# A change to a kernel

A Trainium2 kernel in Tile. Each change is traced through the code before it is run; then its result is given, and at the end why.

## The inputs

From the reference program:

~~~python
D_MODEL = 1024
BATCH = 1
SEQ = 512
DEPTH = 2
BLOCK = 128
EPS = 1e-6
HEAD_DIM = 64
SB_HEADS = 8
SW_HEADS = 8
SW_KV_HEADS = 2
SW_GROUP = SW_HEADS // SW_KV_HEADS
WINDOW = 128
SB_WIDTH = SB_HEADS * HEAD_DIM
SW_Q_WIDTH = SW_HEADS * HEAD_DIM
SW_KV_WIDTH = SW_KV_HEADS * HEAD_DIM
EVEN_SPLITS = [SB_WIDTH, SB_WIDTH, SB_WIDTH, SW_Q_WIDTH, SW_KV_WIDTH, SW_KV_WIDTH]
EVEN_IN_WIDTH = sum(EVEN_SPLITS)
EVEN_OUT_WIDTH = SB_WIDTH + SW_Q_WIDTH
REL_BUCKETS = 32
REL_MAX_DIST = 128
MLA_HEADS = 16
MLA_NOPE_DIM = 64
MLA_ROPE_DIM = 32
MLA_V_DIM = 64
MLA_Q_RANK = 384
MLA_KV_RANK = 256
MLA_DOWN_WIDTH = MLA_Q_RANK + MLA_KV_RANK + MLA_ROPE_DIM
ROPE_THETA = 10000.0
FFN_HIDDEN = -(-8 * D_MODEL // (3 * 256)) * 256
N_EVEN = (DEPTH + 1) // 2
N_ODD = DEPTH // 2
F32 = jnp.float32
DEPTH_2 = 1
MIX_DIM = D_MODEL
RWKV_HEADS = 8
RWKV_HEAD_DIM = 64
RWKV_DIM = RWKV_HEADS * RWKV_HEAD_DIM
LORA_W = 64
LORA_A = 64
LORA_G = 128
DIFF_HEADS = 4
DIFF_HEAD_DIM = 64
Q_BLOCK = 128
def setup_inputs(seed=0):
    out = dict(first_inputs(seed))
    for name, value in second_inputs(seed + 1).items():
        if name != "x":
            out[name + "_2"] = value
    return out
def setup_inputs(seed=0):
    import zlib
    import numpy as np
    out = dict(_drawn_inputs(seed))
    spreads = {}
    factors = {'even_sinks': 2.958,
     'mla_q_norm': 8.0,
     'mla_kv_norm': 7.014,
     'k_k_2': 8.0,
     'ln_x_b_2': 5.959,
     'lambda_q1_2': 4.301,
     'lambda_k1_2': 4.157,
     'lambda_q2_2': 5.789,
     'conv_b_2': 3.486}
    for name, (base, spread) in spreads.items():
        noise = np.random.default_rng([zlib.crc32(name.encode()), seed]).standard_normal(out[name].shape)
        drawn = base * np.exp(spread * noise) if base else spread * noise
        out[name] = __import__('jax').numpy.asarray(drawn.astype(out[name].dtype))
    for name, factor in factors.items():
        out[name] = (out[name] * factor).astype(out[name].dtype)
    return out
~~~

## The kernel

This version passes the check below. Parts that the changes do not touch are left out, as marked.

~~~python
import math
from contextlib import ExitStack
import numpy as np
import concourse.bass as bass
import concourse.tile as tile
from concourse import mybir
F32 = mybir.dt.float32
F32R = mybir.dt.float32r
I32 = mybir.dt.int32
AF = mybir.ActivationFunctionType
ALU = mybir.AluOpType
AX = mybir.AxisListType
# ... lines 13 to 15 left out
D = 1024
NT = 8
FF = 2816
NF = 22
# ... lines 20 to 30 left out
class Edge:
    def __init__(self, net):
        self.net, self.qs = net, [[], []]
        self.sums = net.pb[3].tile([128, S], F32, tag="p", name="sums")
# ... lines 35 to 45 left out
    def norm(self, i):
        net, nc, tt = self.net, self.net.nc, slice(2 * i, 2 * i + 2)
        n = len(self.qs[i])
        for j, q in enumerate(self.qs[i]):
            for t in (2 * i, 2 * i + 1):
                nc.tensor.matmul(self.sums[:, t:t + 1], q[:, t * 128:t * 128 + 128], net.ones[:, 0:1],
                                 start=j == 0 and t == 2 * i, stop=j == n - 1, skip_group_check=True)
        v = net.sm.tile([128, 2], F32, tag="v4", name="v4", bufs=4)
        nc.vector.tensor_scalar(out=v, in0=self.sums[:, tt], scalar1=1.0 / D, scalar2=1e-6, op0=ALU.mult, op1=ALU.add)
        col = net.rsqrt(v, [128, 2], "r4", EDGE)
        nc.vector.tensor_tensor(out=self.dg[:, tt, :], in0=net.ident.unsqueeze(1).to_broadcast([128, 2, 128]),
                                in1=col.unsqueeze(2).to_broadcast([128, 2, 128]), op=ALU.mult)
    def spread(self, i):
        nc = self.net.nc
        ps = self.sums[:, 256:512]
        nc.tensor.matmul(ps, self.net.ones, self.dg[:, 2 * i:2 * i + 2, :].rearrange("p a b -> p (a b)"), start=True, stop=True)
        nc.scalar.copy(out=self.r[:, HALVES[i]], in_=ps)
class Net:
    def __init__(self, tc, A, stack, dbg=None):
# ... lines 65 to 69 left out
        self.xp = stack.enter_context(tc.tile_pool(name="xp", bufs=1))
        self.sm = stack.enter_context(tc.tile_pool(name="sm", bufs=2))
        self.wk = stack.enter_context(tc.tile_pool(name="wk", bufs=2))
# ... lines 73 to 82 left out
    def gap(self, stack, name, at, to, side="left"):
        n = (to - at) % 128 // 4
        if n:
            p_ = stack.enter_context(self.tc.tile_pool(name=name, bufs=1, side=side))
# ... lines 87 to 98 left out
    def trig(self):
        nc = self.nc
        pos = self.xp.tile([128, S], I32, tag="xh0", name="posi")
# ... lines 102 to 108 left out
        v.tensor_scalar(out=a, in0=a, scalar1=self.col("freq"), scalar2=None, op0=ALU.mult)
# ... lines 110 to 120 left out
        v.tensor_scalar(out=n, in0=n, scalar1=self.col("rot_b"), scalar2=self.col("rot_c"), op0=ALU.mult, op1=ALU.add)
        yield
        v.scalar_tensor_tensor(out=a, in0=a, scalar=self.col("rot_a"), in1=n, op0=ALU.mult, op1=ALU.add)
# ... lines 124 to 127 left out
    def col(self, name, k=0, n=1):
        o = CV[name] + k
        return self.cv[:, o:o + n]
# ... lines 131 to 133 left out
    def pool(self, stack, name, bufs=1, space=None):
        kw = {"reuse_waits": "tile"} if space is None else {"space": space}
        return stack.enter_context(self.tc.tile_pool(name=name, bufs=bufs, **kw))
    def chunk(self, ap, eng=None, raw=None, parts=None):
# ... lines 138 to 141 left out
        hi, lo = parts or [self.wp.tile([128, 1024], F32R, tag=n_, name=n_, bufs=2) for n_ in ("whi", "wlo")]
# ... lines 143 to 202 left out
    def bcast(self, psp, col, name, tag="r"):
        nc = self.nc
        dg = self.sm.tile([128, 4, 128], F32, tag="dg", name="dg", bufs=1)
        nc.vector.tensor_tensor(out=dg, in0=self.ident.unsqueeze(1).to_broadcast([128, 4, 128]),
                                in1=col.unsqueeze(2).to_broadcast([128, 4, 128]), op=ALU.mult)
# ... lines 208 to 215 left out
    def rms(self, psp, dim, eps, name, tag="r"):
# ... lines 217 to 222 left out
        col = self.rsqrt(v, [128, 4], "r4", FAST[0])
        return col, self.bcast(psp, col, name, tag)
    def xsplit(self, gname, tag="x"):
        xh = [self.xp.tile([128, S], F32R, tag=f"{tag}h{k}", name=f"xh{k}") for k in range(NT)]
        xl = [self.xp.tile([128, S], F32R, tag=f"{tag}l{k}", name=f"xl{k}") for k in range(NT)]
        for k in range(NT):
            self.prep(k, self.x[k], self.col(gname, k), xh[k], xl[k])
        return xh, xl
    def even_attn(self):
        nc, A = self.nc, self.A
        with ExitStack() as st:
# ... lines 234 to 246 left out
            col, rbc = self.rms(pa, D, 1e-6, "rbc", "a")
            va = pp.tile([128, 4, 512], F32, name="va")
            vb = pp.tile([128, 4, 128], F32, name="vb")
            pss = [p_.tile([128, S], F32, tag=n_, name="psv") for p_, n_ in ((pz, "s"), (pz, "s"), (pz, "s"), (pg, "g"))]
            self.dense_tok(pss, [A["w_va"][c] for c in range(4)], 512, xh, xl, self.early)
            for t in range(4):
                nc.scalar.activation(out=va[:, t, :], in_=pss[t], func=AF.Copy, scale=col[:, t:t + 1])
# ... lines 254 to 266 left out
            def keys(wap, pool, tag):
# ... lines 268 to 276 left out
            def qk(p):
                q = queries(A["w_qka"][2 * p], 0.125, "a")
                return list(zip(q, keys(A["w_qka"][2 * p + 1], w2, "a")))
# ... lines 280 to 297 left out
            nc.vector.tensor_scalar(out=self.nsink, in0=self.col("sink", 0, 8), scalar1=-1.0, scalar2=None, op0=ALU.mult)
            x = qk(0)
            sb_pair(0, x)
            kb = keys(A["w_kb"][0], pp, "b")
# ... lines 302 to 311 left out
            xs, ys, late = {}, {0: y}, [read]
            for o_ in ORD.split():
# ... lines 314 to 316 left out
                elif o_[0] == "q":
                    ys[p] = queries(A["w_qb"][p], -0.125, "b")
                elif o_[0] == "b":
                    sb_pair(p, xs[p], o_[2:])
                else:
                    if late:
                        late.pop()(self.mark)
# ... lines 324 to 329 left out
    def sb_head(self, qk, tri, v, po, pz, w2):
# ... lines 331 to 333 left out
        (qq, ql), (kk, kh) = qk
        later = []
        for kb in (3, 2, 1, 0):
# ... lines 337 to 340 left out
            mm(z, kh[:, c], ql[:, kb * 128:], start=False, stop=True, skip_group_check=True)
# ... lines 342 to 344 left out
            if kb == 2:
                self.mark = at.ins
# ... lines 347 to 362 left out
            for o, n2, parts2, ones2 in later:
                for part in parts2:
                    mm(z[:, n - n2:n], ones2, part, start=False, stop=True, skip_group_check=True)
            later.append((kb, n, parts, ws[1]))
# ... lines 367 to 372 left out
    def sw_bias(self, pp, w2, pa):
# ... lines 374 to 391 left out
        def read(mark):
            with self.tc.issue_after(mark):
                nc.scalar.dma_start(out=bias, in_=dv[:, :, 0:256])
        return bias, read
    def sw_head(self, h, q, k, vb, o, bias, pa, pb, w2):
# ... lines 397 to 413 left out
        nc.scalar.activation(out=st[:, 8:12], in_=st[:, 0:4], func=AF.Exp, bias=self.col("sink", h))
# ... lines 415 to 434 left out
    def project_out(self, banks, w, oh, ol, cut):
        v_, g_ = self.nc.vector, self.nc.gpsimd
# ... lines 437 to 443 left out
        with right, self.tc.tile_pool(name="po", bufs=1, side="right") as pw, self.tc.manual_schedule(engines={mybir.EngineType.PE}):
            n, ws, jobs = 1024 - 128 * cut, [], []
# ... lines 446 to 449 left out
            for i, c in enumerate(HALVES):
                for m in range(8):
                    p_, n_ = banks[(8 * i + m) % len(banks)]
                    ps = p_.tile([128, S], F32, tag=n_, name="pso")[:, 0:256]
                    if not i:
                        ws.append([pw.tile([128, n], F32R, name=f"w{j}{m}") for j in "hl"])
                        self.chunk(self.A[w][m][:, cut * 128:], g_ if m in PJL else None, None, ws[m])
                    jobs.append((m, ps))
# ... lines 458 to 460 left out
                    for m_, ps in jobs:
# ... lines 462 to 464 left out
                    jobs = []
# ... lines 466 to 470 left out
    def mla_attn(self):
        nc, A = self.nc, self.A
        with ExitStack() as st:
# ... lines 474 to 478 left out
            col, rbc = self.rms(pr, D, 1e-6, "rbc")
# ... lines 480 to 487 left out
            kh, kl = [[[pp.tile([128, S], F32R, name=f"k{n}{e}{i}") for i in range(2)] for e in range(2)] for n in "hl"]
            tab = [pp.tile([128, S], F32, name=f"tab{e}") for e in range(2)]
            def down(m):
                p_, n_ = next(places)
                ps = p_.tile([128, S], F32, tag=n_, name="psd")
# ... lines 493 to 495 left out
            def latent(ms, base, gname, dim, name):
                for i, m in enumerate(ms):
# ... lines 498 to 500 left out
                    self.prep(i, c, self.col(gname, i), ch[base + i], cl[base + i])
# ... lines 502 to 526 left out
            for i in range(2):
                nc.scalar.copy(out=ke[0][i][64:128], in_=psr[64:128])
                nc.scalar.copy(out=ke[1][i][0:64], in_=psr[0:64])
                for e in range(2):
                    r = slice(64 - 64 * e, 128 - 64 * e)
                    self.split(kh[e][i][r], kl[e][i][r], ke[e][i][r], nc.gpsimd)
            oh, ol = [[self.xp.tile([128, S], F32R, tag=f"x{n}{k}", name=f"o{n}{k}") for k in range(8)] for n in "hl"]
            kw = None
            for p in range(8):
# ... lines 536 to 541 left out
                kt = [(ke[e][p % 2], kh[e][p % 2], kl[e][p % 2]) for e in range(2)]
# ... lines 543 to 628 left out
    def ffn(self, i, edge):
        nc, A = self.nc, self.A
        v_, s_ = nc.vector, nc.scalar
        wg, wd = A[f"w_gu{i}"], A[f"w_dn{i}"]
        NP = NF // 2
        ET = mybir.EngineType
        with ExitStack() as st:
# ... lines 636 to 638 left out
            pw = st.enter_context(self.tc.tile_pool(name="ffr", bufs=1, side="right"))
            pg = self.banks(*FFB[i])
            place = lambda n: pp.tile([128, 4, 256], F32R if n != "y" else F32, tag="a", name=n, bufs=8)
            own = [(pp, f"t{j}") for j in range(12)] + [(self.xp, f"x{n}{k}") for k in range(8) for n in "hl"]
            own = iter(own + own[8:12])
            two = lambda t: t.rearrange("p (a b) -> p a b", a=2)
            def piece():
                p_, tag = next(own)
# ... lines 647 to 649 left out
            def scaled(q):
                c = HALVES[q // 2]
                for k in range(4):
                    kk = k + 4 * (q % 2)
                    v_.scalar_tensor_tensor(out=y[q][:, k, :], in0=self.x[kk][:, c], scalar=self.col(f"ffn_norm{i}", kk),
# ... lines 655 to 659 left out
            def term(n, x, z):
                t[n] = place("y")
                v_.tensor_sub(out=t[n], in0=x(), in1=z())
                T[n] = self.parts4(t[n], piece)
# ... lines 664 to 666 left out
            def load(b, p, tag=None):
                if p < NP:
# ... lines 669 to 683 left out
            def later(n, fn):
                due.setdefault(now[0] + n, []).append(fn)
            def bank(name):
                return pg.tile([128, S], F32, name=name)
            def pre_c(p):
                sm[p] = pw.tile([128, 1024], F32, tag="s", name="s", bufs=1)
                v_.tensor_add(out=sm[p], in0=raw[2, p], in1=raw[3, p])
# ... lines 691 to 716 left out
            def gated(out, gate, up):
                s_.activation(out=out, in_=gate, func=AF.Silu)
                later(1, lambda: v_.tensor_tensor(out=out, in0=out, in1=up, op=ALU.mult))
            def hidden(p):
                if p < NP - 1:
                    done[p] = place("ah"), place("al")
                else:
                    done[p] = [pw.tile([128, 4, 256], F32R, tag=f"r{b}", name="a", bufs=2) for b in (2, 3)]
                h, l = done[p]
                s_.copy(out=h[:, 0, :], in_=hq[p])
                s_.copy(out=h[:, 1:4, :], in_=hr[p])
                v_.tensor_sub(out=l[:, 0, :], in0=hq[p], in1=f(h[:, 0, :]))
                v_.tensor_sub(out=l[:, 1:4, :], in0=hr[p], in1=f(h[:, 1:4, :]))
            def first(p):
                hq[p] = w2.tile([128, 256], F32, tag="hq", name="hq", bufs=3)
                gated(hq[p], p1[p][:, 0:256], p1[p][:, 256:512])
            def others(p):
                hr[p] = w2.tile([128, 3, 256], F32, tag="hr", name="hr", bufs=1)
                gated(hr[p], cs[p][:, :, 0, :], cs[p][:, :, 1, :])
            def each(n):
                if n == 0:
                    hq[0] = w2.tile([128, 256], F32, tag="hq", name="hq", bufs=3)
                elif 0 not in hr:
                    hr[0] = w2.tile([128, 3, 256], F32, tag="hr", name="hr", bufs=1)
                gated(hr[0][:, n - 1, :] if n else hq[0], quads[n][:, 0:256], quads[n][:, 256:512])
            def run(job, p):
                if job == "q":
                    _, n, q, start = p
                    if start:
                        quads[n] = bank("c")
                    mm(quads[n], (job, p), q, start)
# ... lines 748 to 754 stand in the diff
                    s1[p] = w2.tile([128, S], F32, tag="s1", name="s1", bufs=3)
                    s_.copy(out=s1[p], in_=p1[p])
                elif job == "b":
                    mm(p1[p], (job, p), "B21", False)
                    later(1, lambda: first(p))
                elif job == "c":
                    pb[p] = bank("pb")
                    mm(pb[p], (job, p), "T1", True)
                    m5[p] = self.sm.tile([128, S], F32, tag="rq", name="m5", bufs=1)
                    s_.copy(out=m5[p], in_=pb[p])
                    later(1, lambda: v_.tensor_tensor(out=m5[p], in0=m5[p], in1=s1[p], op=ALU.add))
                elif job == "d":
                    pa[p] = bank("pa")
                    mm(pa[p], (job, p), "T2", True)
                    u[p] = w2.tile([128, S], F32, tag="u", name="u", bufs=1)
                    v_.tensor_tensor(out=u[p], in0=s1[p], in1=pa[p], op=ALU.add)
                elif job == "e":
                    mm(pb[p], (job, p), "B22", False)
                    cs[p] = w2.tile([128, 3, 2, 256], F32, tag="c", name="c", bufs=1)
                    v_.tensor_tensor(out=cs[p][:, 0], in0=two(u[p]), in1=two(pb[p]), op=ALU.add)
                elif job == "f":
                    mm(pa[p], (job, p), "T3", False)
                    v_.tensor_tensor(out=cs[p][:, 2], in0=two(m5[p]), in1=two(pa[p]), op=ALU.add)
                elif job == "g":
                    mm(pa[p], (job, p), "T4", False)
                    v_.tensor_tensor(out=cs[p][:, 1], in0=two(s1[p]), in1=two(pa[p]), op=ALU.add)
                    if p < NP - 1:
                        later(1, lambda: others(p))
                        later(3, lambda: hidden(p))
                    else:
                        others(p)
                        later(2, lambda: hidden(p))
                else:
                    r, m, x0, x1 = p
                    ps = bank("pd")
                    wh, wl = ws.pop((job, p))
                    flat = lambda t, e: t[:, 2 * e:2 * e + 2, :].rearrange("p a b -> p (a b)")
                    for x in range(x0, x1):
                        for e in range(2):
                            c = slice(256 * (x - x0) + 128 * e, 256 * (x - x0) + 128 * e + 128)
                            self.mm3(ps, wh[:, c], wl[:, c], flat(done[x][0], e), flat(done[x][1], e),
                                     x == x0 and e == 0, x == x1 - 1 and e == 1)
                    v_.tensor_tensor(out=self.x[m], in0=self.x[m], in1=ps, op=ALU.add)
            q = lambda b, n, t, start: ("q", (b, n, t, start))
            jobs = [q("A11", 0, "B11", True), q("A21", 2, "B11", True), ("a", 1), ("a", 2),
                    q("A12", 0, "B21", False), q("A22", 2, "B21", False), ("b", 1), ("b", 2),
                    q("A11", 1, "B12", True), q("A21", 3, "B12", True), q("A12", 1, "B22", False), q("A22", 3, "B22", False)]
            rounds = [(r, min(r + ROUND, NP)) for r in range(0, NP, ROUND)]
# ... lines 803 to 809 stand in the diff
                    if j == "D":
                        jobs.append(next(D))
                    elif j != "G":
                        jobs.append((j, p))
                    elif p > 1:
                        jobs.append(("g", p - 1))
            jobs.append(("g", NP - 1))
            jobs += list(D)
            down, dq, nd = {}, [(n, j) for n, j in enumerate(jobs) if j[0] == "D"], [0]
            split_at = {}
            def loads(n):
                while nd[0] < len(dq) and dq[nd[0]][0] <= n + 7 and (nd[0] < 3 or dq[nd[0] - 3][1] in split_at):
                    r, m, x0, x1 = dq[nd[0]][1][1]
# ... lines 823 to 833 stand in the diff
                    if j == "e":
# ... lines 835 to 842 stand in the diff
                raw[key or (b, p)] = r
                nc.sync.dma_start(out=r, in_=wg[p, b])
            fetch = {0: [lambda: block(1, 2, None, 3)], 1: [lambda: block(0, 0, None, 3, "A11")],
                     2: [lambda: load(0, 1), lambda: block(2, 0, None, 3, "A21"), lambda: load(2, 1), lambda: load(3, 1)],
                     5: [lambda: load(3, 2)], 9: [lambda: load(1, 1)], 10: [lambda: load(2, 2)]}
            with self.tc.manual_schedule(engines={ET.PE, ET.DVE, ET.Activation, ET.SP}):
                with self.tc.high_priority(HP):
                    block(0, 0, None, 3, "A11")
                    block(2, 0, None, 3, "A21")
                    block(0, 1, None, 3)
                    block(0, 2, 0, 1)
                    block(1, 0, 1, 1, "A12")
                    block(3, 0, 2, 2, "A22")
                    block(1, 1, 3, 2)
                    for n in range(2):
                        ahead(n)
                    quadrant("B11", 0)
                    quadrant("B21", 1)
                for n, (j, p) in enumerate(jobs):
                    now[0] = n
                    for fn in due.pop(n, []):
# ... lines 864 to 875 stand in the diff
                        for _ in range(2):
                            next(trig, None)
                        if p[1] == 6 and (not i or FAST[1]):
                            for _ in trig:
                                pass
                            self.tables()
                for n in sorted(due):
                    for fn in due[n]:
                        fn()
    def squares(self, k, src, c=slice(0, S), tag="acc"):
        nc = self.nc
        if k == 0:
            if c.start == 0:
                self.acc = self.sm.tile([128, S], F32, tag=tag, name="acc", bufs=1)
            nc.scalar.activation(out=self.acc[:, c], in_=src[:, c], func=AF.Square)
        else:
            t = self.wk.tile([128, S], F32, tag="sqt", name="sqt")[:, c]
            nc.scalar.activation(out=t, in_=src[:, c], func=AF.Square)
            return nc.gpsimd.tensor_add(out=self.acc[:, c], in0=self.acc[:, c], in1=t)
    def bridge(self, psp):
        nc = self.nc
        gg = self.sm.tile([128, 8], F32, name="gg", bufs=1)
        nc.vector.tensor_tensor(out=gg, in0=self.col("final_norm", 0, 8), in1=self.col("ln_pre", 0, 8), op=ALU.mult)
# ... lines 899 to 901 left out
        for k in range(NT):
            self.prep(k, self.x[k], gg[:, k:k + 1], xh[k], xl[k])
            gf = self.col("final_norm", k)
# ... lines 905 to 923 left out
        def keep(ks):
            pin = self.tc.keep_in_program_order
            if ks[0] == 0:
                got["b"] = self.bcast(psp, got["rf"], "rkv")
                self.hsp = self.A["scratch"].tile([NT, 128, S], F32, tag="hsp", name="hsp", bufs=1)
            for k in ks:
                pin(nc.vector.scalar_tensor_tensor(out=self.x[k], in0=self.x[k], scalar=self.col("final_norm", k), in1=got["b"], op0=ALU.mult, op1=ALU.mult))
                if k:
                    pin(nc.scalar.dma_start(out=self.hsp[k - 1], in_=self.x[k - 1]))
            if k == 7:
                pin(nc.scalar.dma_start(out=self.hsp[7], in_=self.x[7]))
        return xh, xl, norms, keep
# ... lines 936 to 951 left out
    def block2_attn(self):
        nc, A = self.nc, self.A
        v_, g_, s_, t_ = nc.vector, nc.gpsimd, nc.scalar, nc.tensor
        with ExitStack() as st:
# ... lines 956 to 961 left out
            xh, xl, norms, keep = self.bridge(pr)
            c8 = pp.tile([128, 64], F32, name="c8")
            omm, oka, hw0, ha0 = c8[:, 0:14], c8[:, 14:18], c8[:, 18:22], c8[:, 22:26]
            v_.tensor_scalar(out=omm, in0=self.col("mu", 0, 14), scalar1=-1.0, scalar2=1.0, op0=ALU.mult, op1=ALU.add)
            v_.tensor_scalar(out=oka, in0=self.col("k_a", 0, 4), scalar1=-1.0, scalar2=1.0, op0=ALU.mult, op1=ALU.add)
            v_.tensor_scalar(out=hw0, in0=self.col("w_decay0", 0, 4), scalar1=0.5, scalar2=None, op0=ALU.mult)
            v_.tensor_scalar(out=ha0, in0=self.col("w_iclr0", 0, 4), scalar1=0.5, scalar2=None, op0=ALU.mult)
            sel2 = self.col("headsel", 0, 2)
            rks = c8[:, 32:40]
            for t in range(4):
                v_.tensor_scalar(out=rks[:, 2 * t:2 * t + 2], in0=sel2, scalar1=self.col("r_k", t), scalar2=None, op0=ALU.mult)
# ... lines 973 to 981 left out
            for i in range(2):
                g_.memset(pb[i][:, 0:1], 0.0)
                g_.memset(e2[i][:, :, 0:1], 1.0)
# ... lines 985 to 992 left out
            def bank(name="psr"):
                p_, n_ = banks[npb[0] % 4]
                npb[0] += 1
                return p_.tile([128, S], F32, tag=n_, name=name)
# ... lines 997 to 1000 left out
            def shift(m, out, ps):
# ... lines 1002 to 1004 left out
                v_.scalar_tensor_tensor(out=out, in0=b[:, 0:S], scalar=self.col("mu", m), in1=out, op0=ALU.mult, op1=ALU.add)
# ... lines 1006 to 1008 left out
            def decays(t):
                d = T[t]
                sw = d["sw"] = w2.tile([128, S], F32, tag="sw", name="sw")
                aa = d["aa"] = w2.tile([128, S], F32, tag="aa", name="aa")
                tc_ = slice(t * 128, t * 128 + 128)
                ps = pc.tile([128, S], F32, tag="c", name="psw")
                t_.matmul(ps, lora[0:64, tc_], wa[0:64], start=True, stop=True)
                self.sigmoid(sw, ps, hw0[:, t:t + 1])
                ps = pc.tile([128, S], F32, tag="c", name="psa")
                t_.matmul(ps, lora[64:128, tc_], wa[64:128], start=True, stop=True)
                self.sigmoid(aa, ps, ha0[:, t:t + 1])
                v_.tensor_tensor_scan(out=sw, data0=smask, data1=sw, initial=0.0, op0=ALU.mult, op1=ALU.add)
                E2 = d["E2"] = e2[t % 2]
                s_.activation(out=E2[:, :, 1:65], in_=sw.rearrange("p (c t) -> p c t", t=64), func=AF.Exp, scale=-DECAY)
                s_.activation(out=sw, in_=sw, func=AF.Exp, scale=DECAY)
                v_.tensor_copy(out=dcs[:, t, :], in_=E2[:, :, 64])
            def project(t, name, m, mid=None, bufs=2):
                T[t][name] = w2.tile([128, S], F32, tag=name, name=name, bufs=bufs)
                shifted(m + t, T[t][name], g_ if name in WP else None, mid)
            def norm1(t):
                d = T[t]
                kk = d["kk"] = w2.tile([128, S], F32, tag="kk", name="kk")
                s_.activation(out=kk, in_=d["k"], func=AF.Square, scale=self.col("k_k", t))
                pn = py.tile([128, S], F32, tag="y", name="pn")
                for b in range(4):
                    t_.matmul(pn[:, 2 * b:2 * b + 2], kk[:, b * 128:b * 128 + 128], sel2, start=True, stop=True)
                n2 = self.sm.tile([128, 8], F32, tag="n2", name="n2")
                v_.tensor_scalar(out=n2, in0=pn[:, 0:8], scalar1=1e-24, scalar2=None, op0=ALU.max)
                rn = self.rsqrt(n2, [128, 8], "rn")
                rnb = d["rnb"] = self.wk.tile([128, 4, 2, 64], F32, tag="sqt", name="rnb")
                s_.copy(out=rnb, in_=rn.rearrange("p (b e) -> p b e", e=2).unsqueeze(3).to_broadcast([128, 4, 2, 64]))
            def norm2(t):
                d = T[t]
                k, kk, aa, sw, r, E2 = (d[n_] for n_ in ("k", "kk", "aa", "sw", "r", "E2"))
                pn = py.tile([128, S], F32, tag="y", name="pnb")
                for b in range(4):
                    t_.matmul(pn[:, b * 128:b * 128 + 128], d["rnb"][:, b].rearrange("p e f -> p (e f)"), self.ident, start=True, stop=True)
                v_.scalar_tensor_tensor(out=kk, in0=k, scalar=self.col("k_k", t), in1=pn, op0=ALU.mult, op1=ALU.mult)
                art = ar[t].rearrange("p (c x) k -> p c (x k)", x=2)
                v_.scalar_tensor_tensor(out=art[:, :, 64:192].rearrange("p c (x k) -> p c x k", x=2), in0=kk.rearrange("p (c x t) -> p c x t", x=2, t=64),
                                        scalar=-1.0, in1=E2[:, :, 0:64].rearrange("p (c x) t -> p c x t", x=2), op0=ALU.mult, op1=ALU.mult)
                v_.tensor_tensor(out=kk, in0=kk, in1=aa, op=ALU.mult)
                g_.tensor_scalar(out=aa, in0=aa, scalar1=self.col("k_a", t), scalar2=oka[:, t:t + 1], op0=ALU.mult, op1=ALU.add)
                v_.tensor_tensor(out=k, in0=k, in1=aa, op=ALU.mult)
                bkv = bk[t]
                B = bkv[:, :, 64:192]
                K = bkv.rearrange("p c (x y) -> p c x y", y=64)[:, :, 0::3, :]
                v_.tensor_tensor(out=B, in0=kk.rearrange("p (c t) -> p c t", t=128), in1=sw.rearrange("p (c t) -> p c t", t=128), op=ALU.mult)
                v_.tensor_tensor(out=K, in0=k.rearrange("p (c x t) -> p c x t", x=2, t=64), in1=sw.rearrange("p (c x t) -> p c x t", x=2, t=64), op=ALU.mult)
                v_.tensor_tensor(out=art.rearrange("p c (x k) -> p c x k", k=64)[:, :, 0::3, :], in0=r.rearrange("p (c x t) -> p c x t", x=2, t=64),
                                 in1=E2[:, :, 1:65].rearrange("p (c x) t -> p c x t", x=2), op=ALU.mult)
                g_.tensor_tensor(out=r, in0=r, in1=k, op=ALU.mult)
                bh = d["bh"] = w2.tile([128, 4, 2, 64], F32, tag="aa", name="bh")
                kh = d["kh"] = w2.tile([128, 4, 2, 64], F32, tag="kk", name="kh")
                dc = dcs[:, t, :].rearrange("p (c x) -> p c x", x=2).unsqueeze(3).to_broadcast([128, 4, 2, 64])
                B4 = B.rearrange("p c (x y) -> p c x y", y=64)
                for x in range(2):
                    g_.tensor_tensor(out=bh[:, :, 1 - x, :], in0=B4[:, :, x, :], in1=dc[:, :, x, :], op=ALU.mult)
                g_.tensor_tensor(out=kh, in0=K, in1=dc, op=ALU.mult)
                if t == 0:
                    self.dump("ar0", ar[0].rearrange("p c t -> p (c t)"))
                    self.dump("bk0", bk[0].rearrange("p c t -> p (c t)"))
            def turn(t, name):
                d, c = T[t], slice(t * 128, t * 128 + 128)
                src = d[name]
                if name != "v":
                    src = src.rearrange("p b x y -> p (b x y)")
                pt = pr.tile([128, 4, 128], F32, tag="r", name="pt")
                for b in range(4):
                    t_.transpose(pt[:, b, :], src[:, b * 128:b * 128 + 128], self.ident)
                if name == "v":
                    s_.copy(out=vt[:, :, c], in_=pt)
                    return
                for x in range(2):
                    h0 = slice(64 * (x ^ (name == "bh")), 64 * (x ^ (name == "bh")) + 64)
                    s_.copy(out=bkt[h0, x::2, c], in_=pt[h0])
            def bonus(t):
# ... lines 1086 to 1091 left out
            places = [[(self.xp, f"x{i}") for i in range(4)], [(self.xp, f"x{i}") for i in range(4, 8)],
                      [(w2, "k"), (w2, "r"), (w2, "sw"), (pp, "wa")], [(pp, "lora"), (w2, "k"), (w2, "r"), (w2, "sw")]]
            G = pp.tile([128, 64, 32], F32, tag="dv", name="G")[:, 0:32, :]
            def within(t, ii):
                for i in ii:
                    par, e = i // 2, i % 2
                    p_, n_ = ((pc, "c"), (pc, "c"), (py, "y"), (pc, "c"))[i]
                    ps = p_.tile([128, 4, 128], F32, tag=n_, name="pslm")
# ... lines 1100 to 1102 left out
                    p_, n_ = places[t][i]
                    l_ = lms[par, e, t] = p_.tile([128, 4, 128], F32, tag=n_, name="lms")
                    v_.tensor_tensor(out=l_, in0=ps, in1=lmask[:, par, :].unsqueeze(1).to_broadcast([128, 4, 128]), op=ALU.mult)
                    for b in range(2):
                        u = slice(64 - 64 * par + 32 * b, 96 - 64 * par + 32 * b)
                        src = l_[u, :, 64 - 64 * par + 32 * b:96 - 64 * par + 32 * b]
                        if b:
                            g_.tensor_scalar(out=G[u, 2 * t + e::8, :], in0=src, scalar1=1.0, scalar2=None, op0=ALU.mult)
                        else:
                            s_.copy(out=G[u, 2 * t + e::8, :], in_=src)
            dp = [(pp, f"d{i}") for i in range(4)] + [(w2, "aa"), (w2, "aa"), (w2, "kk"), (w2, "kk")]
            dq, dk = [None] * 4, [None] * 4
            def diff_qk(i, eng, mid=None):
                h, w = i // 2, (dq, dk)[i % 2]
                if i % 2 == 0:
                    for j, w_ in ((1, dk), (0, dq)):
                        p_, n_ = dp[i + j]
                        w_[h] = p_.tile([128, S], F32, tag=n_, name=f"dqk{i + j}")
                ps = bank("psd")
                self.dense(ps, [A["w_in2"][14 + i]], xh, xl, eng, mid)
                v_.scalar_tensor_tensor(out=w[h], in0=ps, scalar=1.0 if i % 2 else -0.125, in1=rbc, op0=ALU.mult, op1=ALU.mult)
            def diff_v(half):
                pss = [p_.tile([128, 2, 256], F32, tag=n_, name="psdv") for p_, n_ in ((pz, "s"), (ptp, "t"))]
                for c in range(2):
                    hi, lo = self.chunk(A["w_dv"][2 * half + c], g_)
                    for j in range(4):
                        k, cc = 4 * c + j, slice(j * 256, j * 256 + 256)
                        for t in range(4):
                            o, tb = pss[t // 2][:, t % 2, :], slice(t * 128, t * 128 + 128)
                            for i, (a, b) in enumerate(((xh, hi), (xh, lo), (xl, hi))):
                                t_.matmul(o, a[k][:, tb], b[:, cc], start=k == 0 and i == 0 and t % 2 == 0,
                                          stop=k == 7 and i == 2, skip_group_check=True)
                        if k < 7:
                            yield
                for t in range(4):
                    s_.activation(out=dv[:, t, half * 256:half * 256 + 256], in_=pss[t // 2][:, t % 2, :], func=AF.Copy, scale=rc[:, t:t + 1])
            def slot(t, i):
                for n_ in SLOTS[0 if t == 0 else 2 if t == 4 else 1][i].split():
                    n_, x = (n_ + ":").split(":")[:2]
                    if n_ in ("turn", "bonus", "within", "late"):
                        {"turn": lambda: turn(t - 1, x), "bonus": lambda: bonus(t - 1), "late": lambda: norm2(t - 1),
                         "within": lambda: within(t - 1, [int(x)])}[n_]()
                    elif n_ == "keep":
                        if t < 2:
                            keep([int(c) for c in x])
                    elif n_ == "next":
                        if t < 3:
                            decays(t + 1)
                    else:
                        {"norm1": norm1, "norm2": norm2, "decays": decays}[n_](t)
            with self.tc.manual_schedule(engines={mybir.EngineType.PE}):
                first = [bank(), bank()]
                ws = [self.chunk(A["w_in2"][m]) for m in range(2)]
                for ks in (range(7), (7,)):
                    for ps, (hi, lo) in zip(first, ws):
                        for k in ks:
                            c = slice(k * 128, k * 128 + 128)
                            self.mm3(ps, hi[:, c], lo[:, c], xh[k], xl[k], k == 0, k == 7)
                rc = norms()
                kr = [bank(), bank()]
                self.dense(kr[0], [A["w_in2"][6]], xh, xl)
                rbc = self.bcast(pr, rc, "rbc")
                shift(0, wa, first[0])
                s_.activation(out=wa[0:64], in_=wa[0:64], func=AF.Tanh)
                shift(1, gl, first[1])
                self.sigmoid(gl, gl, 0.0)
                for t in range(5):
                    for i, (name, m) in enumerate((("k", 6), ("r", 2), ("v", 10))):
# ... lines 1171 to 1176 left out
                        elif t < 4:
# ... lines 1178 to 1186 left out
                for i in range(4, 8):
                    diff_qk(i, g_)
# ... lines 1189 to 1192 left out
            xs2, uv2, bv2, y2 = [pp.tile([128, 1056], F32, tag=f"bk{i}", name=n_)[:, 0:1024].rearrange("p (a b) -> p a b", a=2) for i, n_ in enumerate(("xs", "uv", "bv", "yy"))]
            yv = lambda t, c: t[:, c % 2, :].rearrange("p (h v) -> p h v", v=64)
            zero = pp.tile([128, S], F32R, tag="zq", name="zero")
            g_.tensor_scalar(out=zero.rearrange("p (a b) -> p a b", a=4), in0=self.ident.unsqueeze(1).to_broadcast([128, 4, 128]),
# ... lines 1197 to 1200 left out
            def rest():
# ... lines 1202 to 1205 left out
                for i in range(2):
                    S2.append(self.xp.tile([128, 4, 2, 64], F32, tag=f"xh{i}", name=f"S{i}"))
                    g_.memset(S2[i], 0.0)
# ... lines 1209 to 1211 left out
            def head_done(h):
                p_, n_ = dp[2 * h + 1]
                mh[4 + h] = p_.tile([128, S], F32R, tag=n_, name=f"mh{4 + h}")
                p_, n_ = dp[2 * h - 2] if h else (w2, "v")
                ml[4 + h] = p_.tile([128, S], F32R, tag=n_, name=f"ml{4 + h}", bufs=None if h else 1)
                self.split(mh[4 + h], ml[4 + h], dq[h])
            work = self.diff_heads(dq, dk, dv, dist2, lam, take, ptp, head_done)
            fill = lambda n, of=work: [next(of, None) for _ in range(n)]
            banks = {}
            def chunk_in(c):
                cp, par = c // 2, c % 2
                U, V = E[1 - par], E[par]
                p_, n_ = ((pr, "r"), (py, "y"))[c % 2]
                b = banks[c] = p_.tile([128, 512], F32, tag=n_, name="pxy")
# ... lines 1226 to 1229 left out
            def chunk_out(c):
# ... lines 1231 to 1235 left out
                if par:
                    bv, y = yv(bv2, cp), yv(y2, cp)
                    g_.tensor_tensor(out=bv, in0=vt[:, cp, :].rearrange("p (h v) -> p h v", v=64),
                                     in1=bon[:, cp, :].unsqueeze(2).to_broadcast([128, 8, 64]), op=ALU.mult)
                    g_.tensor_tensor(out=y, in0=y, in1=bv, op=ALU.add)
                    self.group_norm(y)
            def norm_out(cp):
# ... lines 1243 to 1245 left out
                for t in range(4):
                    s_.activation(out=yr[t][:, cp * 128:cp * 128 + 128], in_=pt[:, t, :], func=AF.Identity,
                                  scale=self.col("ln_x_w", t), bias=self.col("ln_x_b", t))
# ... lines 1249 to 1255 left out
            with self.tc.manual_schedule(engines={mybir.EngineType.PE}):
                TT = [pp.tile([128, 4, 2, 64], F32, tag=n_, name="TT") for n_ in ("pb0", "pb1", "e20", "e21")]
                pm = pp.tile([128, 4, 8, 32], F32, tag="bk2", name="pm")
                half = [(64 - 64 * par, slice(64 - 64 * par, 96 - 64 * par), slice(96 - 64 * par, 128 - 64 * par)) for par in range(2)]
                for t in range(4):
                    for _, lo, hi in half:
                        g_.memset(TT[t][hi, :, :, 0:32], 0.0)
# ... lines 1263 to 1284 left out
                for c in range(8):
# ... lines 1286 to 1307 left out
                    if c < 7:
# ... lines 1309 to 1311 left out
                        for e in range(2):
# ... lines 1313 to 1315 left out
                            else:
                                old = S2[c % 2][E[e], :, e, :]
                                g_.tensor_tensor(out=new, in0=old, in1=dcs[E[e], :, c:c + 1].to_broadcast([64, 4, 64]), op=ALU.mult)
# ... lines 1319 to 1333 left out
            for t in range(4):
# ... lines 1335 to 1337 left out
                self.split(mh[t], ml[t], yr[t], g_ if t in SPL else v_)
# ... lines 1339 to 1346 left out
            def weights(m):
# ... lines 1348 to 1350 left out
                elif m in (3, 7):
# ... lines 1352 to 1360 left out
            def early():
                dvt = pp.tile([128, 2, 1024], F32R, tag="dv", name="wk")
                own = [None, None, [pp.tile([128, 1056], F32R, tag=f"bk{i}", name="wk")[:, 0:1024] for i in (2, 3)], (dvt[:, 0, :], dvt[:, 1, :])]
                ws.extend(self.chunk(A["w_gu2"][m], None, None, own[m]) for m in range(NFIRST))
# ... lines 1365 to 1374 left out
            self.post(self.take, product, mh, ml, "ln_post", lambda m: mo[m // 2][:, m % 2, :], 2, weights,
                      lambda k, c: self.prep(k, self.x[k], self.col("ln_ffn_pre", k), xh[k], xl[k], c, "rkv"), early, after)
        return xh, xl, first
    def post(self, take, product, yh, yl, gname, spare, nh, kept, then, early=lambda: None, after=lambda i, mid: mid()):
# ... lines 1379 to 1381 left out
        for m in range(8 - nh):
# ... lines 1383 to 1386 left out
            nc.scalar.activation(out=mo[m], in_=ps, func=AF.Copy, scale=self.col(gname, m))
# ... lines 1388 to 1393 left out
        sums = take("n")
# ... lines 1395 to 1401 left out
        def half(i, at={}):
            c, qs, n = halves[i], [sq], 0
            for m, w in zip(range(8 - nh, 8), ws):
# ... lines 1405 to 1412 left out
                nc.scalar.activation(out=mo[m][:, c], in_=ps, func=AF.Copy, scale=self.col(gname, m))
                qs.append(q)
            return qs
        def norm(i, qs):
            tt = slice(2 * i, 2 * i + 2)
            for j, q in enumerate(qs):
                for t in (2 * i, 2 * i + 1):
                    nc.tensor.matmul(sums[:, t:t + 1], q[:, t * 128:t * 128 + 128], self.ones[:, 0:1],
                                     start=j == 0 and t == 2 * i, stop=j == nh, skip_group_check=True)
            v = self.sm.tile([128, 2], F32, tag="v4", name="v4", bufs=4)
            nc.vector.tensor_scalar(out=v, in0=sums[:, tt], scalar1=1.0 / D, scalar2=1e-6, op0=ALU.mult, op1=ALU.add)
            col = self.rsqrt(v, [128, 2], "r4", FAST[3])
            nc.vector.tensor_tensor(out=dg[:, tt, :], in0=self.ident.unsqueeze(1).to_broadcast([128, 2, 128]),
                                    in1=col.unsqueeze(2).to_broadcast([128, 2, 128]), op=ALU.mult)
# ... lines 1427 to 1453 left out
        v_ = self.nc.vector
# ... lines 1455 to 1496 left out
    def diff_heads(self, dq, dk, dv, dist2, lam, take, pt, done):
        nc = self.nc
        n4 = [(h, b) for h in range(4) for b in BORD[h]]
        sc, ws, po, sums, late = {}, {}, {}, {}, []
# ... lines 1501 to 1503 left out
        def squares(h):
            e = self.sm.tile([128, 4], F32, tag="deps", name="deps")
            nc.vector.scalar_tensor_tensor(out=e, in0=sums[h], scalar=1e-5 / (1.0 - LAM_INIT) ** 2, in1=sums[h], op0=ALU.mult, op1=ALU.mult)
            v4, _ = self.meansq(pt, 128 * (1.0 - LAM_INIT) ** 2, e, "t")
            r = self.rsqrt(v4, [128, 4], "r4", FAST[2])
            late.append((2, lambda: norm(h, r)))
        def norm(h, r):
            rb = self.bcast(pt, r, "rq", "t")
            nc.vector.scalar_tensor_tensor(out=dq[h], in0=dq[h], scalar=self.col("subln"), in1=rb, op0=ALU.mult, op1=ALU.mult)
            done(h)
        for i in range(16 + LAG[1]):
            if i < 16:
                h, b = n4[i]
                n = 128 * b + 128
                if i % 4 == 0:
                    sums[h] = self.sm.tile([128, 4], F32, tag="dsum", name="dsum")
                sb = sums[h][:, b:b + 1]
# ... lines 1521 to 1532 left out
            if j >= 0:
# ... lines 1534 to 1537 left out
                if j % 4 == 3:
# ... lines 1539 to 1541 left out
                    late.append((1, lambda h=h: squares(h)))
                yield
            due, late[:] = [g for n, g in late if n == 0], [(n - 1, g) for n, g in late if n]
            for g in due:
                g()
        while late:
            late.pop(0)[1]()
            yield
    def conv_ffn(self, xh, xl, first, out):
        nc, A = self.nc, self.A
        with ExitStack() as st:
            pp = self.pool(st, "cf", 1)
            w2 = self.pool(st, "cfw", 2)
            col, rbc = self.rms(self.last, D, 1e-6, "rq", "t")
# ... lines 1556 to 1622 left out
def tiles(w, cols=None):
    K, M = w.shape
    return np.ascontiguousarray(w.reshape(K // 128, 128, M // 128, 128).transpose(2, 1, 0, 3).reshape(M // 128, 128, K))
def ktiles(w, n):
    K, M = w.shape
    return np.ascontiguousarray(w.reshape(K // (128 * n), n, 128, M).transpose(0, 2, 1, 3).reshape(K // (128 * n), 128, n * M))
# ... lines 1629 to 1632 left out
def layout(I):
    I = {k: np.asarray(v) for k, v in I.items()}
# ... lines 1635 to 1675 left out
    sw = (r32 + 16) % 32
    o["w_mdn"] = tiles(wd[:, np.concatenate([384 + np.arange(256), 640 + np.concatenate([r32, sw, r32, sw]), np.arange(384)])])
    uq = I["mla_w_uq"][0]
    n64 = np.arange(64)
    rot = np.concatenate([64 + r32, 64 + sw])
# ... lines 1681 to 1708 left out
    vec("k_a", I["k_a_2"][0])
# ... lines 1710 to 1746 left out
    r0 = np.maximum(rel, 1).astype(np.float32)
# ... lines 1748 to 1758 left out
EDGE = 1
# ... lines 1760 to 1766 left out
VF = (3, 2, 2, 2)
WARM = (13,)[0]
MG = (1, 0, 2, 3, 3)
PLACES = (0, 0, 1, 1, 0, 0)
FFB = ((0, 0, 1, 1, 1, 2, 2), (0, 0, 1, 1, 1, 2, 2))
NAT = (3, 9, 2)
NFIRST = (4,)[0]
OORD = (0, 1, 5, 6, 2, 3, 4)
KORD = (4, 5, 6, 0, 1, 2, 3, 7)
TAIL = (1,)
U = (0, 1, 2, 3)
V = (3, 2, 1, 0)
BORD = (U, U, U, U)
MKL = (1, 1)
MQL = (1, 1)
ORD = 'k1 b1 s0 k2 q1 k3 s1 q2 b2 b3 q3 s2 s3'
DONE = [4, 0, 1, 5, 2, 3, 6, 7]
ON_DVE = (11, 15)
SPL = (2, 3)
FILLS = (2, 2, 1, 6, 6, 0, 0)
LAG = (2, 3)
WP = ()
SLOTS = [["", "", "", "", "norm1 decays", "next keep:01"],
         ["late keep:2", "turn:v keep:3", "keep:4", "within:0 within:1 norm1 keep:5", "turn:bh bonus keep:6", "next turn:kh within:2 within:3 keep:7"],
         ["late", "turn:v", "", "within:0 within:1", "within:2 within:3 bonus", "turn:bh turn:kh"]]
CUT = (5, 5)
NEWT = 1
FAST = (0, 0, 0, 1)
POOL = (1, 3, 5, 7)
def build(tc, A, out):
    with ExitStack() as st:
        A["scratch"] = st.enter_context(tc.tile_pool(name="scratch", bufs=2, space=DRAM))
        net = Net(tc, A, st)
        net.ffn(0, net.even_attn())
        net.ffn(1, net.mla_attn())
        net.conv_ffn(*net.block2_attn(), out)
def kernel(**inputs):
    import concourse.bacc as bacc
    from concourse.bass_utils import run_bass_kernel_spmd
    nc = bacc.Bacc("TRN2", target_bir_lowering=False, num_devices=1)
    arrays = layout(inputs)
    A = {n: nc.dram_tensor(n, a.shape, mybir.dt.from_np(a.dtype), kind="ExternalInput").ap() for n, a in arrays.items()}
    out = nc.dram_tensor("outT", (NT, 128, S), F32, kind="ExternalOutput").ap()
    with tile.TileContext(nc, schedule_with_timeline_sim=True) as tc:
        build(tc, A, out)
    r = run_bass_kernel_spmd(nc, [arrays], core_ids=[0])
    return np.ascontiguousarray(r.results[0]["outT"].reshape(D, S).T).reshape(1, S, D)
~~~

## The check

Each version is built for the chip and then run in the instruction-level simulator with its race detector on. The run must end, and the outputs must be finite and agree with the reference within bounds. A version can fail by a data race, a semaphore race, a deadlock, NaN or inf, wrong values, a read of memory that it has not written, or a refusal by the build. The simulator fills memory that was never written with NaN and refuses most reads of bytes that still belong to an earlier tile. Tile gives a tile its slot at its first write; tiles of one tag take their slots in the order in which the code first writes them, while other ready work may be reordered; a deadlock over slots is found when the kernel is built.

## Change 1, to the kernel above

~~~diff
--- before.py
+++ after.py
@@ -748,7 +748,7 @@
                     if not start:
                         later(1, lambda: each(n))
                         if n == 3:
-                            later(3, lambda: hidden(0))
+                            later(6, lambda: hidden(0))
                 elif job == "a":
                     p1[p] = bank("p1")
                     mm(p1[p], (job, p), "B11", True)
@@ -803,7 +803,7 @@
             D = iter([("D", (r, m, *r_)) for r, r_ in enumerate(rounds) for m in range(8)])
             for p in range(1, NP):
                 if p < 3:
-                    order = "cGdef"
+                    order = "cdGef"
                 else:
                     order = ("acGdbefDD", "aDcGDdDbeDf", "aDcDGdbef")[p % ROUND]
                 for j in order:
@@ -823,11 +823,11 @@
                     t = down[r, m, x0, x1] = early()
                     nc.sync.dma_start(out=t[:, :256 * (x1 - x0)], in_=wd[m][:, 256 * x0:256 * x1])
                     nd[0] += 1
-            def ahead(n):
+            def ahead(n, sums=True):
                 if n < len(jobs):
                     split(*jobs[n])
                     split_at[jobs[n]] = n
-                if n + 1 < len(jobs):
+                if n + 1 < len(jobs) and sums:
                     j, p = jobs[n + 1]
                     if j == "c":
                         pre_c(p)
@@ -835,8 +835,8 @@
                         pre_e(p)
             also = {0: [lambda: edge.norm(1)], 1: [lambda: edge.spread(1)]}
             turn = {2: lambda: quadrant("B12", 2), 3: lambda: quadrant("B22", 3),
-                    4: lambda: term("T1", lambda: y[2], lambda: y[0]), 6: lambda: term("T2", lambda: y[3], lambda: t["T1"]),
-                    8: lambda: term("T3", lambda: y[3], lambda: y[2]), 13: lambda: term("T4", lambda: y[1], lambda: t["T2"])}
+                    5: lambda: term("T1", lambda: y[2], lambda: y[0]), 7: lambda: term("T2", lambda: y[3], lambda: t["T1"]),
+                    9: lambda: term("T3", lambda: y[3], lambda: y[2]), 16: lambda: term("T4", lambda: y[1], lambda: t["T2"])}
             trig = self.trig() if i == 0 else iter(())
             def block(b, p, tag, n, key=None):
                 r = early() if tag is None else pw.tile([128, 1024], F32, tag=f"r{tag}", name="r", bufs=n)
@@ -864,12 +864,14 @@
                         fn()
                     for fn in fetch.get(n, []):
                         fn()
-                    ahead(n + 2)
+                    ahead(n + 2, n != 13)
                     if n > 4:
                         loads(n)
                     if n in turn:
                         turn[n]()
                     run(j, p)
+                    if n == 13:
+                        pre_c(2)
                     for fn in also.get(n, []):
                         fn()
                     if j == "D" and p[0] == len(rounds) - 1:
~~~

### Trace

1. The diff in order.
   - Hunk 1: `hidden(0)` is queued 6 jobs after quadrant job n=3 instead of 3. It touches `hq[0]`, `hr[0]` and two tiles of tag "a".
   - Hunk 2: for p < 3 the order becomes "cdGef", so `("d", 2)` precedes `("g", 1)`. It touches PSUM "pa" and the SBUF tags "u" and "c".
   - Hunk 3: `ahead` gains `sums`, which can skip `pre_c`/`pre_e`.
   - Hunk 4: terms T1..T4 move from jobs 4, 6, 8, 13 to 5, 7, 9, 16.
   - Hunk 5: at job 13 the sums are skipped and `pre_c(2)` follows `run`, on tag "s".

2. Job numbers. The fixed list holds 12 jobs: 0 q0, 1 q2, 2 a1, 3 a2, 4 q0, 5 q2, 6 b1, 7 b2, 8 q1, 9 q3, 10 q1, 11 q3. For p=1, G adds nothing (`elif p > 1`), giving 12 c1, 13 d1, 14 e1, 15 f1. For p=2 the old list was 16 c2, 17 g1, 18 d2, 19 e2, 20 f2. The new one is 16 c2, 17 d2, 18 g1, 19 e2, 20 f2. p=3 starts at 21.

3. Hunk 1: does `hidden(0)` still read live tiles? Job 11 queues it for 17. `each(3)` runs at 12 and its multiply at 13, so `hr[0]` is complete by then. The next tile of "hr" (bufs=1) is `hr[1]`, made by `others(1)`. That is queued by g1 at 18 for 19, after 17. "hq" has bufs=3: `hq[0]`, then `hq[1]` at 7 and `hq[2]` at 8. The fourth comes after b3, beyond job 21. This holds.

4. Hunk 4 with tag "a", bufs=8. If the four y tiles share that tag through `place`, T1..T4 are numbers five to eight and `hidden(0)` makes the ninth and tenth. T4 at 16 still precedes `hidden(0)` at 17, so no ninth tile comes before the last reader of y[1] or `t["T2"]`. Who needs the terms? c1 at 12 needs T1 (5), d1 at 13 needs T2 (7), f1 at 15 needs T3 (9), and g1 at 18 needs T4 (16). Their inputs are ready: y[2] from turn 2, y[3] from turn 3, T1 before T2, and T2 before T4. If `parts4` takes four pieces each, T4 takes `own[8:12]`, the pieces of B12, whose last readers are jobs 8 and 9. That is before 16.

5. Hunks 3 and 5: is `sm[2]` written in time and late enough? At n=13, `ahead(15, False)` splits f1 only. Then `pre_c(2)` runs, reading `raw[2, 2]` (fetched at 10) and `raw[3, 2]` (fetched at 5). The split for c2 is called by `ahead(16)` at n=14, after it. "s" has bufs=1, so what still reads `sm[1]`? `pre_e(1)` is called by `ahead(13)` at n=11 and the split of e1 at n=12. Both precede 13. The bodies of `split` and `pre_e` are left out, but no use of `sm[1]` is called for after 12 unless g1's split uses it, which the printed lines do not show.

6. Hunk 2, PSUM: d2 now starts `pa[2]` at 17 while `pa[1]` is still needed by g1 at 18 (`mm(pa[p], (job, p), "T4", False)`). With one slot for "pa" this would be a cycle on PE. `self.banks` and the meaning of FFB are left out, so the place stays open and no finding rests on it.

7. Hunk 2, tag "u": `u[1]` is written at 13 and read by e1 at 14. `u[2]` is written at 17. One buffer is enough.

8. Hunk 2, tag "c" in `w2`: `cs[p] = w2.tile([128, 3, 2, 256], F32, tag="c", name="c", bufs=1)`, made in job e. `cs[1]` gets its slot at e1, job 14. Who reads it last? g1 queues `later(1, lambda: others(p))`. `others` calls `gated(hr[p], cs[p][:, :, 0, :], cs[p][:, :, 1, :])`, which emits the Silu on ScalarE at once. The multiply goes through a second `later(1, ...)`, with `in1=up`, that is `cs[1][:, :, 1, :]`.

9. Timing by hand in the old order: g1 at 17, `others(1)` popped at the head of 18, and the multiply popped at the head of 19. Then `run("e", 2)` at 19 writes `cs[2]`. The multiply is ahead of that write on VectorE, by exactly the head-of-loop position of `due.pop(n, [])`.

10. New order: g1 is at 18. At the head of 19 `now[0]` is 19, so `others(1)` emits the Silu and files the multiply under 20. Still in iteration 19, `run("e", 2)` makes `cs[2]`, and its first write is `v_.tensor_tensor(out=cs[p][:, 0], in0=two(u[p]), in1=two(pb[p]), op=ALU.add)` on VectorE. Only at the head of 20 is the multiply that reads `cs[1]` emitted, also on VectorE.

11. Can the scheduler swap the two? The region is `manual_schedule(engines={ET.PE, ET.DVE, ET.Activation, ET.SP})`, so VectorE keeps the written order. `cs[2]` needs the single slot of tag "c". That slot is released only after every access of `cs[1]`, the multiply included. The multiply stands behind the `cs[2]` write on the same in-order queue. The write waits for the release, and the release waits for an instruction behind the write. Could another buffer serve? `bufs=1` is explicit on this tag. Could the multiply use another tile? `up` is a view bound when `gated` was called, so it is `cs[1]`.

12. Other trips, for comparison. With ROUND taken as 3 from the three strings, p=3 runs "acGdbefDD": 21 a, 22 c, 23 g2, 24 d, 25 b, 26 e. `others(2)` runs at 24 and the multiply at 25, before e3 at 26. In the other two strings G also stands at least three jobs ahead of e. Only p=2 now has G directly in front of e, with gap 1 where 2 is the least that works. The last trip has `others(p)` at once in g10, with no further e behind it.

13. Does anything fail earlier? Names and shapes are unchanged, SBUF sizes do not grow, and the moved `pre_c(2)` has its inputs. The "pa" question would, if real, give the same kind of cycle. The slot cycle at job 19 is certain on every schedule, because the order is fixed by hand. It should be found as a deadlock over slots when the kernel is built, already in `ffn(0, ...)`. The forecast is a deadlock between the `cs[2]` write and the late multiply on `cs[1]`.

Verdict before the run: it deadlocks (chance of passing: 4 in 100).

### Result

The version deadlocked.

~~~text
DeadlockException: Deadlock detected!
Tile posi_5863 (needed by I-5864, InstDMACopy from kernel.py::102) is waiting for a slot of tag 'xh0' of pool 'xp' (bufs=1); all of that tag's slots are held by t_2666.
Tile r_3274 (needed by I-3275, InstDMACopy from kernel.py::675) is waiting for a slot of tag 'r0' of pool 'ffr' (bufs=1); all of that tag's slots are held by r_3061.
Tile c_3265 (needed by I-3266, InstTensorTensor from kernel.py::774) is waiting for a slot of tag 'c' (without tag= or offset=, a tile's tag is its name) of pool 'ffw' (bufs=1); all of that tag's slots are held by c_3087.
If the tiles on a line above must be live at the same time, raise bufs= for their tag or give some of them another tag.
  line 1812, in kernel: with tile.TileContext(nc, schedule_with_timeline_sim=True) as tc:
~~~

## Trying a fix

Steps 10 and 11 found it: c_3265, tag 'c' with bufs=1, is cs[2] written by I-3265 in e2; c_3087 is cs[1], whose multiply comes later. Calling others(1) inside g1 files it for job 19's head, while d2 stays ahead of g1.

~~~diff
--- before.py
+++ after.py
@@ -780,5 +780,5 @@
                     v_.tensor_tensor(out=cs[p][:, 1], in0=two(s1[p]), in1=two(pa[p]), op=ALU.add)
                     if p < NP - 1:
-                        later(1, lambda: others(p))
+                        later(1, lambda: others(p)) if p > 1 else others(p)
                         later(3, lambda: hidden(p))
                     else:
~~~

The Silu now comes in job 18 and the multiply at the head of 19, before cs[2] is written. hr[1] is written after hidden(0) at 17 and read by hidden(1) at 21. VectorE reached I-3265, beyond the u[2] sum that reads pa[2], so "pa" likely holds two tiles. The waits for 'r0' and 'xh0' look like consequences; the left-out splits and loads are the remaining risk. Chance of passing: 86 in 100.

The patched version passed the check.

The run confirms that the cycle is cured, though not on a chip, and that d2 may run before g1. It gives up one job of delay before the p=1 Silu; moving `G` back would have cost the new order. The printed strings for p ≥ 3 show no second place to mend.

The tries' "I-3265" is wrong: the message says "needed by I-3266". That "pa" holds two tiles was a guess at left-out lines; the pass supports two slots.

## Why change 1 failed

With `bufs=1`, the next tile of a tag can be written only after the last use of the tile before it, and where that use and the write stand on one engine whose order is fixed by hand, the use must also be written earlier. That a tile gets its slot at its first write comes from the check's description; that the slot is kept until the last access fits the message. Before the change g1 was job 17, which put the multiply at the head of 19, just ahead of the write in e2.

On a chip. The build stops while the instructions are being ordered, so no program exists and nothing reaches a chip.

The trace in hindsight. The forecast was right. Steps 8, 10 and 11 decided it, and they hold: one slot for "c", e2 at 19, the multiply at 20.

Step 4 assumed four pieces from `parts4`, step 5 left the bodies of `split` and `pre_e` open, and step 12 took ROUND as 3; these rest on left-out lines.

The patched version keeps every line of the change and passes. So the order doubted in step 6 does not deadlock, and the moved terms, `later(6, lambda: hidden(0))` and `pre_c(2)` after job 13 pass together with it. No run tested one of these hunks alone.

To carry over. When a job moves in a hand-ordered schedule, follow its nested `later` calls to the last uses of each tile it touches. Check that a use on an in-order engine is emitted before that engine's first write of the tile that takes the slot (with bufs=1, the next tile of that tag).
